# A change to a kernel

A Trainium2 kernel in raw Bass. Each change is traced through the code before it is run; then its result is given, and at the end why.

## The inputs

From the reference program:

~~~python
D_MODEL = 1024
BATCH = 1
SEQ = 512
DEPTH = 1
D_MIX = D_MODEL
HEAD_DIM = 64
RWKV_WIDTH = D_MIX // 2
SB_WIDTH = D_MIX - RWKV_WIDTH
RWKV_HEADS = RWKV_WIDTH // HEAD_DIM
SB_HEADS = SB_WIDTH // HEAD_DIM
DECAY_LORA = 64
ICLR_LORA = 64
SHIFT_COLS = 3 * RWKV_WIDTH + DECAY_LORA + ICLR_LORA
RWKV_COLS = SHIFT_COLS + RWKV_WIDTH
SB_COLS = 4 * SB_WIDTH
IN_COLS = RWKV_COLS + SB_COLS
Q_BLOCK = 128
NORM_EPS = 1e-6
GN_EPS = 64e-5
N_MIXERS = 4
CHUNK = 64
CONV_K = 5
PLE_DIM = 256
GDN_QK_HEADS = 8
GDN_V_HEADS = 16
GDN_HEAD_DIM = 128
GDN_KEY_WIDTH = GDN_QK_HEADS * GDN_HEAD_DIM
GDN_VAL_WIDTH = GDN_V_HEADS * GDN_HEAD_DIM
GDN_CONV_CH = 2 * GDN_KEY_WIDTH + GDN_VAL_WIDTH
GDN_IN = GDN_CONV_CH + GDN_VAL_WIDTH + 4 * GDN_V_HEADS
M2_D_INNER = 2 * D_MODEL
M2_HEAD_DIM = 64
M2_HEADS = M2_D_INNER // M2_HEAD_DIM
M2_GROUPS = 4
M2_HEADS_PER_GROUP = M2_HEADS // M2_GROUPS
M2_STATE = 128
M2_CONV_CH = M2_D_INNER + 2 * M2_GROUPS * M2_STATE
HG_EXPAND = 128
GLA_HEADS = 4
def setup_inputs(seed=0):
    out = dict(first_inputs(seed))
    for name, value in second_inputs(seed + 1).items():
        if name != "x":
            out[name + "_2"] = value
    return out
def setup_inputs(seed=0):
    import zlib
    import numpy as np
    out = dict(_drawn_inputs(seed))
    spreads = {}
    factors = {'decay_w2': 3.48,
     'k_k': 6.434,
     'k_a': 4.229,
     'rwkv_ln_w': 4.797,
     'rwkv_ln_b': 7.968,
     'sb_norm_g': 4.571,
     'gdn_norm_w_2': 5.218,
     'moe_b_group_2': 140.477,
     'moe_b_router_2': 18.805}
    for name, (base, spread) in spreads.items():
        noise = np.random.default_rng([zlib.crc32(name.encode()), seed]).standard_normal(out[name].shape)
        drawn = base * np.exp(spread * noise) if base else spread * noise
        out[name] = jnp.asarray(drawn.astype(out[name].dtype))
    for name, factor in factors.items():
        out[name] = (out[name] * factor).astype(out[name].dtype)
    return out
~~~

## The kernel

This version passes the check below. Parts that the changes do not touch are left out, as marked.

~~~python
from contextlib import ExitStack
import math
import numpy as np
import concourse.bass as bass
from concourse import mybir
F32 = mybir.dt.float32
U8 = mybir.dt.uint8
U32 = mybir.dt.uint32
I32 = mybir.dt.int32
ALU = mybir.AluOpType
ACT = mybir.ActivationFunctionType
X_AXIS = mybir.AxisListType.X
P = 128
SEQ, D = 512, 1024
NT = SEQ // P
ND = D // P
HD = 64
# ... lines 18 to 29 left out
LEVELS = 7
CLAMP = 80.0
LNCLAMP = 44.0
class Steps:
# ... lines 34 to 38 left out
    def step(self, name=None):
        self.k += 1
        if name is not None:
            self.names[name] = self.k
        n, self.owed = 1 + self.owed, 0
        return self.sem, self.unit * n
    def skip(self, name):
        self.k += 1
        self.names[name] = self.k
        self.owed += 1
# ... lines 49 to 55 left out
    def at(self, name, i=None):
        if "steps" in self.names or "per iteration" in self.names:
            return self.sem, self.value(self.names[name], i)
        return self.sem, self.value(self.names.get(name, 1), i)
# ... lines 60 to 77 left out
def build(nc, a, out, book):
# ... lines 79 to 89 left out
    ident = sb("ident", [P, P])
# ... lines 91 to 96 left out
    quad = sb("quad", [P, LEVELS - 1, 4, HD], U8)
# ... lines 98 to 106 left out
    ps = ctx.enter_context(nc.psum_tensor("ps", [P, 8, 512], F32))
# ... lines 108 to 175 left out
    def _(act):
        act.preload_act_table_set("natural_log_exp_and_others")
        for name, at, n in PARAMS:
# ... lines 179 to 185 left out
        act.wait_ge(*su_dve.at("c clamped"))
# ... lines 187 to 202 left out
    def _(pool):
# ... lines 204 to 211 left out
        keep(ident[:], GE[:], [[1, P]], ALU.is_ge, 0, -1)
        pool.nop().then_inc(*su_pool.step("ident"))
# ... lines 214 to 221 left out
        for e in range(2):
            er = slice(e * HD, e * HD + HD)
            link(pool.tensor_copy(identc[er, :], ident[er, er]))
        for lv in range(LEVELS - 1):
# ... lines 226 to 245 left out
    def _(pe):
        pe.wait_ge(*su_pool.at("ident"))
        pe.wait_ge(par_in, 16 * (len(PARAMS) + 4))
        pe.transpose(ps[:, 0, 0:61], prm[0:61, :], ident[0:61, 0:61])
        for h in range(2):
            pe.transpose(ps[:, 0, P + 80 * h:P + 80 * h + 80], cnv[0:80, h, :], ident[0:80, 0:80])\
# ... lines 252 to 261 left out
        for k in range(ND):
            for t in range(NT):
                mm = pe.transpose(ps[:, k, t * P:(t + 1) * P], xs[:, t, k * P:(k + 1) * P], ident[:])
# ... lines 265 to 267 left out
    def _(dve):
# ... lines 269 to 274 left out
        link(dve.tensor_scalar(ct[:, 0, :], par[:, PAR_C:PAR_C + 8], -CLAMP, None, ALU.max), "c clamped")
# ... lines 276 to 319 left out
    sig = take(2, SEQ)
# ... lines 321 to 340 left out
    Tc = take(2, NT, HD)
    TTc = take(2, NT, HD)
    Vc = take(2, NT, HD)
    HALF = (slice(0, HD), slice(HD, P))
# ... lines 345 to 367 left out
    rw_pe, rw_dve, rw_act, rw_pool = steps("rwkv_products"), steps("rwkv_vector"), steps("rwkv_scalar"), steps("rwkv_pool")
    lora_in, rw0_in, rw_in = sem("lora_in"), sem("rwkv_first_weights_in"), steps("rwkv_weights_in", 16)
    rw2_in = steps("rwkv_second_factors_in", 16)
    sb0_in, sb_in = sem("stick_first_weights_in"), steps("stick_weights_in", 16)
# ... lines 372 to 382 left out
    def _(sp):
# ... lines 384 to 392 left out
        sb_in.credit(sp)
        sp.wait_ge(*lo_pe.end())
        def body(n, last):
            for s in (rw_in, rw2_in, sb_in):
# ... lines 397 to 413 left out
            for j in range(4):
                sp.dma_start(wsb[:, :, j, :], w_in[:, :, bass.ds(n * -P + (sb_last - P + j * RW), P)]).then_inc(*sb_in.step("in"))
            sb_in.close()
        pairs_loop(sp, body)
    @runs("tensor")
    def _(pe):
        after(pe, SETUP)
        pe.wait_ge(lora_in, 16)
        for k in range(ND):
            mm = pe.matmul(ps[:, 0, :], wlora[:, k, :], hT[:, k, :], start=(k == 0), stop=(k == ND - 1))
        mm.then_inc(*lo_pe.step("z"))
        pe.wait_ge(rw0_in, 64)
        for j in range(4):
            for k in range(ND):
                mm = pe.matmul(ps[:, 1 + j, :], wq[:, k, j, :], hT[:, k, :], start=(k == 0), stop=(k == ND - 1))
            mm.then_inc(*lo_pe.step(f"proj {j}"))
        pe.wait_ge(sb0_in, 64)
        for j in range(2):
            for k in range(ND):
                mm = pe.matmul(ps[:, 5 + j, :], wsb[:, k, j, :], hT[:, k, :], start=(k == 0), stop=(k == ND - 1))
            mm.then_inc(*lo_pe.step(f"sb {j}"))
        lo_pe.close()
        NEXT = [(wsb, 0, "sb q"), (wsb, 1, "sb k"), (wq, 0, "proj 0"), (wq, 1, "proj 1"), (wq, 2, "proj 2"), (wq, 3, "projected")]
        KEPT = ["sb q", "sb k", "raw 0", "raw 1"]
        def next_products(n, lo, hi):
            for s in range(lo, hi):
                i, k = s // ND, s % ND
                w, j, name = NEXT[i]
                if k == 0 and i >= 2:
                    pe.wait_ge(*rw_act.at(KEPT[i - 2], n))
# ... lines 444 to 450 stand in the diff
            pe.wait_ge(*lo_act.end())
            pe.wait_ge(*lo_dve.end())
            pe.wait_ge(*lo_pool.end())
            pe.wait_ge(*rw_act.at("sb k", n - 1))
            for j in range(NT):
                for h in range(2):
                    r = slice(h * HD, h * HD + HD)
                    pe.matmul(ZP[h][:, OFF[j]:OFF[j] + WID[j]], qk[r, 1, j * P:(j + 1) * P], qk[r, 0, j * P:SEQ], start=(j < 3), stop=False)
            for h in range(2):
                for j in range(NT):
                    mm = pe.matmul(ZP[h][:, OFF[j]:OFF[j] + P], ident[:], NEG[:], start=False, stop=(j != 1))
                mm.then_inc(*rw_pe.step(f"sb z {h}"))
            pe.wait_ge(*rw_dve.at("var eps", n - 1))
            pe.wait_ge(*rw_act.at("raw 3", n - 1))
            pe.wait_ge(*rw2_in.at("in", n))
            for j in range(2):
# ... lines 467 to 473 stand in the diff
            pe.wait_ge(*rw_act.at("kk^2", n))
            pe.matmul(ps[:, 6, :], pairs[:], tmp2[:, 0, :], start=True, stop=True).then_inc(*rw_pe.step("kk sums"))
            def remainders(h):
                pe.wait_ge(*rw_dve.at(f"sb sp {h}", n))
                for j in range(NT):
                    o = OFF[j]
                    mm = pe.matmul(ZP[h][:, o:o + WID[j]], NGE2[:], spl[h][:, o:o + WID[j]], start=False, stop=(j == NT - 1),
                                   skip_group_check=True)
                    for i in range(j + 1, NT):
                        mm = pe.matmul(ZP[h][:, o + (i - j) * P:o + WID[j]], NON[:], spl[h][:, OFF[i]:OFF[i] + WID[i]],
                                       start=False, stop=(i == NT - 1), skip_group_check=True)
                mm.then_inc(*rw_pe.step(f"sb R {h}"))
            remainders(0)
            pe.wait_ge(*rw_act.at("sb g", n))
            for t in range(NT):
                for k in range(ND):
                    mm = pe.matmul(ps[:, 7, t * P:(t + 1) * P], hT[:, k, t * P:(t + 1) * P], wsb[:, k, 2, :],
                                   start=(k == 0), stop=(k == ND - 1))
            mm.then_inc(*rw_pe.step("sb v"))
            remainders(1)
            pe.wait_ge(*rw_dve.at("rkr", n))
            pe.matmul(ps[:, 6, :], pairs[:], tmp2[:, 1, :], start=True, stop=True).then_inc(*rw_pe.step("bonus sums"))
            pe.wait_ge(*rw_dve.at("factors", n))
            pe.wait_ge(*rw_pool.at("factors", n))
            pe.wait_ge(*rw_act.at("sb v", n))
            for c in range(NT):
                cs = slice(c * P, c * P + P)
                if c == 1:
                    pe.wait_ge(*rw_dve.at("bonus", n))
                if c >= 2:
                    pe.wait_ge(*rw_act.at(f"tok {c - 2}", n))
                for j, src in enumerate((BK[:, 0, cs], BK[:, 1, cs], rkv[:, 2, cs])):
                    mm = pe.transpose(ps[:, 7 - c % 2, j * P:(j + 1) * P], src, ident[:])
                mm.then_inc(*rw_pe.step(f"tok {c}"))
            pe.wait_ge(*rw_act.at("sb weights 1", n))
            for c in range(NT):
                cs = slice(c * P, c * P + P)
                if c >= 2:
                    pe.wait_ge(*rw_dve.at(f"Q 1 {c - 2}", n))
                for part in range(2):
                    for h in range(2):
                        r = slice(h * HD, h * HD + HD)
                        ar = AR[r, c, :, :].rearrange("p j t -> p (j t)")
                        mm = pe.matmul(ps[:, 2 * (c % 2) + h, 256 * part:256 * part + 256], BK[r, part, cs], ar, start=True, stop=True)
                        if part:
                            mm.then_inc(*rw_pe.step(f"Q {h} {c}"))
                for h in range(2):
                    r = slice(h * HD, h * HD + HD)
                    mm = pe.matmul(ps[:, 4 + h, cs], AR[r, c, 0, :], BK[r, 0, cs], start=True, stop=True)
                    if c == NT - 1:
                        mm.then_inc(*rw_pe.step(f"A {h}"))
# ... lines 525 to 535 stand in the diff
                        r = slice(h * HD, h * HD + HD)
# ... lines 537 to 542 stand in the diff
                    pe.wait_ge(*rw_dve.at(f"T {h} {lv - 1}", n))
                    pe.nop().then_inc(admitted, 1)
                    for c in range(NT):
                        if top:
                            mm = pe.matmul(ps[HALF[0], 1 + 3 * h, c * HD:(c + 1) * HD], N_[HALF[1], h, c, HALF[0]], TTc[HALF[1], h, c, :], start=True, stop=True)
                        else:
# ... lines 549 to 555 stand in the diff
                        mm.then_inc(*rw_pe.step("sb O"))
# ... lines 557 to 580 stand in the diff
                for h in range(2):
                    r = slice(h * HD, h * HD + HD)
                    pe.matmul(ps[:, 4 * h, 0:HD], AR[r, c, 0, :], S0[r, :], start=True, stop=False)
                    mm = pe.matmul(ps[:, 4 * h, 0:HD], Q[:, h, c, 2, :], tok[:, c, 2, r], start=False, stop=True)
# ... lines 585 to 591 stand in the diff
                    r = slice(h * HD, h * HD + HD)
                    mm = pe.matmul(ps[:, 1, r], TT_[:, h, c, :], RU[:, r], start=True, stop=True)
                mm.then_inc(*rw_pe.step(f"U {c}"))
                fill(c, 1)
                pe.wait_ge(*rw_act.at(f"U {c}", n))
                for h in range(2):
                    r = slice(h * HD, h * HD + HD)
                    pe.matmul(ps[r, 2, 0:HD], tok[:, c, 0, r], U[:, r], start=True, stop=False)
                    mm = pe.matmul(ps[r, 2, 0:HD], tok[:, c, 1, r], tok[:, c, 2, r], start=False, stop=True)
                mm.then_inc(*rw_pe.step(f"S1 {c}"))
                fill(c, 2)
                for h in range(2):
                    r = slice(h * HD, h * HD + HD)
                    pe.matmul(ps[r, 7, cs], U[:, r], Q[:, h, c, 1, :], start=True, stop=False)
                    pe.matmul(ps[r, 7, cs], tok[:, c, 2, r], Q[:, h, c, 3, :], start=False, stop=False)
                    mm = pe.matmul(ps[r, 7, cs], S0[r, :], AR[r, c, 1, :], start=False, stop=True)
                mm.then_inc(*rw_pe.step(f"Y {c}"))
                fill(c, 3)
            pe.wait_ge(*rw_act.at("Y", n))
            pe.matmul(ps[:, 7, :], pairs[:], ysb, start=True, stop=True).then_inc(*rw_pe.step("mean"))
            if not last:
                next_products(n, 40, 44)
            pe.wait_ge(*rw_act.at("Y dev^2", n))
            pe.matmul(ps[:, 7, :], pairs[:], ysq, start=True, stop=True).then_inc(*rw_pe.step("var"))
            if last:
                rw_pe.skip("projected")
                rw_pe.settle(pe)
            else:
                next_products(n, 44, 48)
# ... lines 621 to 623 left out
    def _(act):
# ... lines 625 to 628 left out
        S = lo_act
        act.wait_ge(*lo_pool.end())
        act.wait_ge(*lo_pe.at("z"))
        link(act.activation(loraraw[:, 1:SEQ + 1], ps[:, 0, :], ACT.Copy), "z")
        act.wait_ge(*lo_dve.at("clamped"))
# ... lines 634 to 636 left out
        for j in range(4):
            act.wait_ge(*lo_pe.at(f"proj {j}"))
            act.activation(mixraw[:, j, 1:SEQ + 1] if j < 3 else gpair, ps[:, 1 + j, :], ACT.Copy).then_inc(*lo_act.step())
        QSCALE = (HD ** -0.5, 1.0)
        for j in range(2):
            act.wait_ge(*lo_pe.at(f"sb {j}"))
            act.activation(qk[:, j, :], ps[:, 5 + j, :], ACT.Copy, scale=QSCALE[j]).then_inc(*lo_act.step())
        lo_act.close()
        S = rw_act
        rw_act.credit(act)
        def body(n, last):
            rw_act.begin(n)
            if last:
                first = 4
                act.wait_ge(*su_pool.at("zeros"))
                act.dma_start(yd[first * P:, :].rearrange("(p n) (c d) -> p (n c) d", p=P, d=256),
                              zeros[:].unsqueeze(1).to_broadcast([P, (NTAB - first) * (D // 256), 256])).then_inc(zeroed, 16)
            def logs(h):
                act.wait_ge(*rw_pe.at(f"sb z {h}", n))
                link(act.activation(wt[:, h, :], ZP[h], ACT.Abs))
                link(act.activation(wt[:, h, :], wt[:, h, :], ACT.Exp, scale=-1.0))
                link(act.activation(wt[:, h, :], wt[:, h, :], ACT.Ln, bias=1.0), f"sb ln {h}")
            def weights(h):
# ... lines 660 to 666 stand in the diff
            act.wait_ge(*rw_dve.at("k", n))
            act.activation(tmp2[:, 0, :], rkv[:, 1, :], ACT.Square, scale=pc[:, 5:6]).then_inc(*rw_act.step("kk^2"))
            logs(1)
            act.wait_ge(*rw_pe.at("sb g", n))
            act.activation(graw, ps[:, 7, :], ACT.Copy).then_inc(*rw_act.step("sb g"))
            act.wait_ge(*rw_dve.at("g clamped", n))
            link(act.activation(sg, sg, ACT.Exp, scale=-1.0))
            link(act.activation(sg, sg, ACT.Ln, bias=1.0))
            link(act.activation(sg, sg, ACT.Exp, scale=-1.0), "sigmoid g")
            act.wait_ge(*rw_dve.at("kk clamped", n))
            link(act.activation(kk, kk, ACT.Ln, scale=2.0 ** 24))
            act.activation(kk, kk, ACT.Exp, scale=-0.5, bias=lnshift[:, 0:1]).then_inc(*rw_act.step("kk rsqrt"))
            act.wait_ge(*rw_dve.at("centred", n))
            act.activation(fac[:, 0, :], mid, ACT.Exp, scale=-DECAY).then_inc(*rw_act.step())
            act.activation(E1, gsum, ACT.Exp, scale=-DECAY).then_inc(*rw_act.step())
            act.activation(E2, gsum, ACT.Exp, scale=DECAY).then_inc(*rw_act.step())
            act.activation(E3, E3, ACT.Exp, scale=-DECAY).then_inc(*rw_act.step("decays"))
            weights(0)
            act.wait_ge(*rw_pe.at("sb v", n))
            act.activation(vtok.rearrange("p t c -> p (t c)"), ps[:, 7, :], ACT.Copy).then_inc(*rw_act.step("sb v"))
            weights(1)
            for c in range(NT):
                act.wait_ge(*rw_pe.at(f"tok {c}", n))
                act.activation(tok[:, c, :, :].rearrange("p j t -> p (j t)"), ps[:, 7 - c % 2, 0:3 * P], ACT.Copy)\
                   .then_inc(*rw_act.step(f"tok {c}"))
            act.wait_ge(*rw_dve.at("sb g clamped", n))
            link(act.activation(sgs, sgs, ACT.Exp, scale=-1.0))
            link(act.activation(sgs, sgs, ACT.Ln, bias=1.0))
            link(act.activation(sgs, sgs, ACT.Exp, scale=-1.0), "sb sigmoid")
            for h in range(2):
                act.wait_ge(*rw_pe.at(f"A {h}", n))
                act.activation(N_[:, h, :, :].rearrange("p c t -> p (c t)"), ps[:, 4 + h, :], ACT.Copy)\
                   .then_inc(*rw_act.step(f"N {h}"))
            for lv in range(1, LEVELS):
                for h in range(2):
                    q = HALF[0] if lv == LEVELS - 1 else slice(0, P)
# ... lines 703 to 711 stand in the diff
                    act.activation(osq, ps[:, 7, :], ACT.Square).then_inc(*rw_act.step("sb O^2"))
            act.wait_ge(*rw_dve.at("sb sums eps", n))
            link(act.activation(osq, osq, ACT.Ln))
            act.activation(osq, osq, ACT.Exp, scale=-0.5).then_inc(*rw_act.step("sb rstd"))
            def keep(i, name):
                if last:
                    return rw_act.skip(name)
                act.wait_ge(*rw_pe.at(("sb q", "sb k", "proj 0", "proj 1", "proj 2", "projected")[i], n))
                src = ps[:, 5 + i % 2, :]
                if i < 2:
                    act.activation(qk[:, i, :], src, ACT.Copy, scale=QSCALE[i]).then_inc(*rw_act.step(name))
                elif i < 5:
                    act.activation(mixraw[:, i - 2, 1:SEQ + 1], src, ACT.Copy).then_inc(*rw_act.step(name))
                else:
                    act.activation(gpair, src, ACT.Copy).then_inc(*rw_act.step(name))
            act.wait_ge(*rw_dve.at("silu g", n))
            for c in range(NT):
                act.wait_ge(*rw_pe.at(f"RU {c}", n))
                act.activation(RU.rearrange("p (h t) -> p h t", h=2), ps[:, 0:5:4, 0:HD], ACT.Copy).then_inc(*rw_act.step(f"RU {c}"))
                act.wait_ge(*rw_pe.at(f"U {c}", n))
                if c:
                    act.wait_ge(*rw_pe.at(f"Y {c - 1}", n))
                act.activation(U, ps[:, 1, 0:P], ACT.Copy).then_inc(*rw_act.step(f"U {c}"))
                keep(c, ("sb q", "sb k", "raw 0", "raw 1")[c])
            act.wait_ge(*rw_pe.at(f"Y {NT - 1}", n))
            act.activation(ysb, ps[:, 7, :], ACT.Copy).then_inc(*rw_act.step("Y"))
# ... lines 738 to 750 left out
    def _(pool):
# ... lines 752 to 755 left out
        S = lo_pool
# ... lines 757 to 760 left out
        link(pool.memset(TT_[HALF[1], :, :, HALF[0]], 0.0))
# ... lines 762 to 766 left out
        def identity(S):
            pool.tensor_tensor(TTc.rearrange("p h c t -> p (h c) t"), repeat(identc[:], 2 * NT), repeat(ones[:, 0:HD], 2 * NT), ALU.mult)\
# ... lines 769 to 771 left out
        S = rw_pool
        rw_pool.credit(pool)
        def body(n, last):
# ... lines 775 to 781 left out
            for h in range(2):
                pool.wait_ge(*rw_dve.at(f"T {h} {LEVELS - 2}", n))
                for q in HALF:
                    link(pool.tensor_tensor(TT_[q, h, :, q], TTc[q, h, :, :], repeat(ones[q, 0:HD], NT), ALU.mult), f"TT {h}")
# ... lines 786 to 790 left out
    def _(dve):
        def link(ins, name=None):
            ins.then_inc(*S.step(name))
            dve.wait_ge(*S.last())
        def chunks(ap):
            return ap.rearrange("p (c t) -> p c t", c=NT)
        after(dve, SETUP)
        S = lo_dve
        dve.wait_ge(*lo_act.at("z"))
        mu = par[:, PAR_MULORA:PAR_MULORA + 1]
        link(dve.tensor_tensor(lora, loraraw[:, 0:SEQ], loraraw[:, 1:SEQ + 1], ALU.subtract))
        link(dve.scalar_tensor_tensor(out=lora, in0=lora, scalar=mu, in1=loraraw[:, 1:SEQ + 1], op0=ALU.mult, op1=ALU.add))
        link(dve.tensor_scalar(tmp2[0:HD, 0, :], lora[0:HD, :], -CLAMP / 2, None, ALU.max), "clamped")
        dve.wait_ge(*lo_act.at("exp"))
        link(dve.tensor_scalar(lora[0:HD, :], tmp2[0:HD, 0, :], 2.0, -1.0, ALU.mult, ALU.add))
        lo_dve.close()
        S = rw_dve
        rw_dve.credit(dve)
        def body(n, last):
            rw_dve.begin(n)
            dve.wait_ge(*lo_pool.end())
            dve.tensor_scalar(sbg, par[:, bass.ds(n * -1 + (PAR_SBG + NPAIR - 1), 1)], 1.0, None, ALU.mult).then_inc(*rw_dve.step())
            link(dve.tensor_scalar(pc[:, 0:10], par[:, bass.ds(n + PAR_PAIR, 10, 4)], 1.0, None, ALU.mult))
# ... lines 814 to 820 stand in the diff
                   .then_inc(*rw_dve.step(f"sb sp {h}"))
            for j in (1, 0, 2):
                if j == 1:
                    dve.wait_ge(*lo_act.end())
                dve.wait_ge(*rw_act.at(f"raw {j}", n - 1))
                link(dve.tensor_tensor(rkv[:, j, :], mixraw[:, j, 0:SEQ], mixraw[:, j, 1:SEQ + 1], ALU.subtract))
                link(dve.scalar_tensor_tensor(out=rkv[:, j, :], in0=rkv[:, j, :], scalar=pc[:, j:j + 1],
                                              in1=mixraw[:, j, 1:SEQ + 1], op0=ALU.mult, op1=ALU.add),
                     "k" if j == 1 else None)
                if j == 1:
                    softplus(0)
            dve.wait_ge(*rw_act.at("raw 3", n - 1))
            dve.tensor_scalar(sg, gpair, -LNCLAMP, None, ALU.max).then_inc(*rw_dve.step("g clamped"))
            dve.wait_ge(*rw_act.at("sigmoids", n))
            for c in range(NT):
                cs = slice(c * P, c * P + P)
                dve.tensor_tensor_scan(gsum[:, cs], ones[:], sig[:, 0, cs], 0.0, ALU.mult, ALU.add).then_inc(*rw_dve.step())
            dve.wait_ge(*rw_dve.last())
            link(dve.tensor_copy(mid, chunks(gsum)[:, :, HD - 1]))
            link(dve.tensor_tensor(chunks(gsum), chunks(gsum), bcast(mid, P), ALU.subtract))
            link(dve.tensor_tensor(E3, gsum, sig[:, 0, :], ALU.subtract), "centred")
            dve.wait_ge(*rw_pe.at("kk sums", n))
            link(dve.tensor_scalar(kk, ps[:, 6, :], 1e-24, None, ALU.max), "kk clamped")
            softplus(1)
            link(dve.tensor_scalar(tmp2[:, 0, :], sig[:, 1, :], -1.0, pc[:, 6:7], ALU.add, ALU.mult))
            dve.wait_ge(*rw_act.at("kk rsqrt", n))
            link(dve.scalar_tensor_tensor(out=kk, in0=rkv[:, 1, :], scalar=pc[:, 5:6], in1=kk, op0=ALU.mult, op1=ALU.mult))
            link(dve.scalar_tensor_tensor(out=rkv[:, 1, :], in0=tmp2[:, 0, :], scalar=1.0, in1=rkv[:, 1, :],
                                          op0=ALU.add, op1=ALU.mult), "k'")
            link(dve.scalar_tensor_tensor(out=tmp2[:, 1, :], in0=rkv[:, 0, :], scalar=pc[:, 7:8], in1=rkv[:, 1, :],
                                          op0=ALU.mult, op1=ALU.mult), "rkr")
            dve.wait_ge(*rw_act.at("decays", n))
            dve.scalar_tensor_tensor(out=AR[:, :, 0, :], in0=chunks(kk), scalar=-1.0, in1=chunks(E3),
                                     op0=ALU.mult, op1=ALU.mult).then_inc(*rw_dve.step())
            link(dve.tensor_tensor(BK[:, 0, :], kk, sig[:, 1, :], ALU.mult))
            dve.tensor_tensor(BK[:, 0, :], BK[:, 0, :], E2, ALU.mult).then_inc(*rw_dve.step("factors"))
            link(dve.tensor_tensor(fac[:, 1, 0:3], chunks(E1)[:, 0:3, P - 1], fac[:, 0, 1:4], ALU.mult))
            dve.wait_ge(*rw_pe.at("bonus sums", n))
            link(dve.tensor_tensor(bonus, ps[:, 6, :], rkv[:, 2, :], ALU.mult), "bonus")
            dve.wait_ge(*rw_act.at("sb g", n))
            dve.tensor_scalar(sgs, graw, -LNCLAMP, None, ALU.max).then_inc(*rw_dve.step("sb g clamped"))
            for c in range(NT):
                for h in range(2):
                    dve.wait_ge(*rw_pe.at(f"Q {h} {c}", n))
                    dve.tensor_tensor(Q[:, h, c, :, :].rearrange("p j t -> p (j t)"), ps[:, 2 * (c % 2) + h, :],
                                      maskQ.rearrange("p j t -> p (j t)"), ALU.mult).then_inc(*rw_dve.step(f"Q {h} {c}"))
            dve.wait_ge(*rw_pool.at("identity", n - 1))
            dve.wait_ge(*rw_dve.last())
            for h in range(2):
# ... lines 870 to 875 stand in the diff
                for h in range(2):
                    dve.wait_ge(*rw_pe.at(f"TT {h} {lv}", n))
                    hold(dve).then_inc(*rw_dve.step())
                    if lv < LEVELS - 1:
                        dve.copy_predicated(TTc[:, h, :, :], repeat(quad[:, lv, 0, :], NT), ps[:, 3 + 3 * h, 0:NT * HD].rearrange("p (c t) -> p c t", c=NT))\
                           .then_inc(*rw_dve.step(f"T {h} {lv}"))
# ... lines 882 to 887 stand in the diff
                if lv == 5:
                    dve.wait_ge(*rw_pe.at("sb O sums", n))
                    dve.wait_ge(*rw_act.at("sb O^2", n))
                    dve.tensor_scalar(osq, ps[:, 0, :], 1.0 / HD, NORM_EPS, ALU.mult, ALU.add).then_inc(*rw_dve.step("sb sums eps"))
            link(dve.memset(S0, 0.0), "S0 0")
            for c in range(NT - 1):
                dve.wait_ge(*rw_pe.at(f"S1 {c}", n))
                link(dve.tensor_tensor(S1, ps[:, 2, 0:HD], S0, ALU.add))
                dve.wait_ge(*rw_pe.at(f"Y {c}", n))
                link(dve.tensor_scalar(S0, S1, fac[:, 1, c:c + 1], None, ALU.mult), f"S0 {c + 1}")
                if c == 0:
                    dve.wait_ge(*rw_act.at("sb rstd", n))
                    link(dve.scalar_tensor_tensor(out=osb, in0=osb, scalar=sbg, in1=osq, op0=ALU.mult, op1=ALU.mult))
                    dve.tensor_tensor(yT[:, bass.ds(n * -1 + (2 * NPAIR - 1), 1), :].rearrange("p a (i b) -> p (a i) b", b=NT),
                                      osb.rearrange("p (b i) -> p i b", b=NT), sgs.rearrange("p (i b) -> p i b", b=NT), ALU.mult)\
                       .then_inc(*rw_dve.step())
            dve.wait_ge(*rw_pe.at("mean", n))
            link(dve.scalar_tensor_tensor(out=ysb, in0=ps[:, 7, :], scalar=-1.0 / HD, in1=ysb, op0=ALU.mult, op1=ALU.add),
                 "Y dev")
            dve.wait_ge(*rw_pe.at("var", n))
            link(dve.tensor_scalar(ysq, ps[:, 7, :], 1.0 / HD, GN_EPS, ALU.mult, ALU.add), "var eps")
            dve.wait_ge(*rw_act.at("rstd", n))
            link(dve.tensor_tensor(ysb, ysb, ysq, ALU.mult))
# ... lines 911 to 930 left out
    def _(pe):
# ... lines 932 to 941 left out
        for k in range(ND):
            for t in range(NT):
                mm = pe.transpose(ps[:, k, t * P:(t + 1) * P], xtok[:, t, k * P:(k + 1) * P], ident[:])
# ... lines 945 to 947 left out
    def _(act):
# ... lines 949 to 957 left out
        for k in range(ND):
            act.wait_ge(*o1_pe.at(f"x^T {k}"))
            act.activation(hT[:, k, :], ps[:, k, :], ACT.Copy).then_inc(*o1_act.step(f"hT {k}"))
# ... lines 961 to 1032 left out
    last = Stage(steps("last_head_products"), steps("last_head_vector"), steps("last_head_scalar"),
                 ago=Stage(loop.pe, loop.dve, loop.act, LOOPS - 1))
# ... lines 1035 to 1092 left out
    def _(pe):
# ... lines 1094 to 1156 left out
        def solved(s, st):
            cc = blocks(st)
            if st == 0:
                pe.wait_ge(*s.ago.dve.at(f"T 1 {LEVELS - 1}", s.ago.i))
# ... lines 1161 to 1198 left out
        def v_tokens(s, scan):
# ... lines 1200 to 1205 left out
            for c in range(NT):
                cs = slice(c * P, c * P + P)
                for e in range(2):
                    mm = pe.transpose(ps[:, 7 - c // 2, 256 * (c % 2) + P * e:256 * (c % 2) + P * e + P], cv[:, 2 + e, cs], ident[:])
            mm.then_inc(*s.pe.step("v tokens"))
        def k_tokens(s):
            pe.wait_ge(*s.act.at("v tokens", s.i))
            for c in range(NT):
                cs = slice(c * P, c * P + P)
                mm = pe.transpose(ps[:, 6, cs], cv[:, 1, cs], ident[:])
            mm.then_inc(*s.pe.step("k tokens"))
        def y_columns(s, tokens):
# ... lines 1218 to 1220 left out
            for e in range(2):
                for c in range(NT):
                    mm = pe.transpose(ps[:, 7 - e, c * P:(c + 1) * P], oacc[:, c, e, :], ident[:])
                mm.then_inc(*s.pe.step(f"o^T {e}"))
        def levels(s, scan):
            for g in range(2):
# ... lines 1227 to 1230 left out
                for m in range(8):
                    for q in HALF:
                        mm = pe.matmul(small(3 * g + 2, m)[q, :], Nn[q, 2 * g + m // 4, m % 4, q], ident[q, q], start=True, stop=True)
                mm.then_inc(*s.pe.step(f"N^T {g}"))
            for lv in range(1, LEVELS):
                top = lv == LEVELS - 1
                for st in range(3):
                    if st < 2:
# ... lines 1239 to 1244 left out
                        if top:
                            for m in (0, 2, 1, 3, 4, 6, 5, 7):
                                to, of = HALF if m % 4 < 2 else HALF[::-1]
                                mm = pe.matmul(small(3 * g, m)[to, :], Nn[of, 2 * g + m // 4, m % 4, to], TTgc[of, g, m, :], start=True, stop=True)
                        else:
                            for m in range(8):
                                for q in HALF:
                                    mm = pe.matmul(small(3 * g, m)[q, :], Nn[q, 2 * g + m // 4, m % 4, q], TTgc[q, g, m, :], start=True, stop=True)
                        mm.then_inc(*s.pe.step(f"V {g} {lv}"))
                        if top:
                            for m in (0, 2, 1, 3, 4, 6, 5, 7):
                                q = HALF[m % 4 // 2]
                                mm = pe.matmul(small(3 * g + 1, m)[q, :], TTgc[q, g, m, :], ident[q, q], start=True, stop=True)
                            mm.then_inc(*s.pe.step(f"Tt {g} {lv}"))
                    if st:
                        g = st - 1
                        pe.wait_ge(*s.act.at(f"T {g} {lv}" if top else f"V {g} {lv}", s.i))
                        if not top:
                            pe.wait_ge(*s.dve.at(f"turned {g} {lv}", s.i))
                        pe.nop().then_inc(admitted, 1)
                        for m in (0, 2, 1, 3, 4, 6, 5, 7):
                            for q in (HALF[m % 4 // 2],) if top else HALF:
# ... lines 1267 to 1272 left out
                if lv == LEVELS - 2 and scan:
# ... lines 1274 to 1346 left out
    def _(act):
        def link(ins, S, name=None):
# ... lines 1349 to 1351 left out
        S = ab_act
        act.wait_ge(*ab_pe.at("ab"))
        link(act.activation(ab.rearrange("p t c -> p (t c)"), ps[:, 0, 0:256], ACT.Copy), S, "ab")
# ... lines 1355 to 1365 left out
        for d in range(2):
            r = slice(32 * d, 32 * d + 32)
            link(act.activation(gcT[r, :], ps[r, 2 + d, :], ACT.Copy), S, "rows")
        ab_act.close()
        def centre(s, j):
            act.wait_ge(*s.pe.at("projected" if PLACE[j] == 3 else f"proj {j}", s.i))
            act.wait_ge(*s.dve.at("columns", s.i))
            act.activation(cv[:, j, :], ps[:, 6 + PLACE[j] % 2, :], ACT.Copy, scale=taps[:, TAPS // 2, j:j + 1])\
               .then_inc(*s.act.step(f"centre {j}"))
        def sigmoid(s, j):
            act.wait_ge(*s.dve.at(f"clamped {j}", s.i))
# ... lines 1377 to 1395 left out
        def keep_v(s, st):
# ... lines 1397 to 1399 left out
            act.activation(fl(vn), ps[:, 0, :], ACT.Copy).then_inc(*s.act.step(f"v' {st}"))
        def scaled_q(s, st):
# ... lines 1402 to 1404 left out
            for b in range(4):
                act.activation(qs[:, b, :], ps[:, 2, b * P:(b + 1) * P], ACT.Copy, scale=pcg[:, 3, cc[b // 2], b:b + 1])\
                   .then_inc(*s.act.step(f"qS {st}"))
        def identity(s):
            act.wait_ge(*s.dve.at("silu 3", s.i))
            act.wait_ge(*s.dve.at("unit 0", s.i))
            act.activation(TTgc.rearrange("p g m t -> p (g m) t"), repeat(identc[:], 16), ACT.Copy).then_inc(*s.act.step("identity"))
        def keep_z(s, half):
# ... lines 1413 to 1415 left out
            act.activation(zr[:, 2 * half:2 * half + 2, :].rearrange("p t c -> p (t c)"), ps[:, 7 - half, :], ACT.Copy)\
               .then_inc(*s.act.step(f"z raw {half}"))
        def sigmoid_z(s, k):
            act.wait_ge(*(s.act.at(("z exp", "z ln")[k - 1], s.i) if k else s.dve.at("z clamped", s.i)))
# ... lines 1420 to 1430 left out
        def keep_y(s, e):
            act.wait_ge(*s.pe.at(f"o^T {e}", s.i))
            at = slice(2 * LOOPS + e, 2 * LOOPS + e + 1) if s.i is None else bass.ds(s.i * 2 + e, 1)
            act.activation(yT[:, at, :].rearrange("p a t -> p (a t)"), ps[:, 7 - e, :], ACT.Copy).then_inc(*s.act.step(f"y {e}"))
        def levels(s, scan):
# ... lines 1436 to 1438 left out
            act.activation(qkc, cv[:, 0:2, :], ACT.Copy).then_inc(*s.act.step("q k"))
            for lv in range(1, LEVELS):
                if lv == LEVELS - 1 and scan:
                    for e in (1, 0):
                        keep_y(s, e)
                for g in range(2):
                    act.wait_ge(*s.pe.at(f"V {g} {lv}", s.i))
                    act.activation(Vgc[:, g, :, :].rearrange("p m t -> p (m t)"), ps[:, 3 * g, :], ACT.Copy).then_inc(*s.act.step(f"V {g} {lv}"))
                    if lv == LEVELS - 1:
                        act.wait_ge(*s.pe.at(f"Tt {g} {lv}", s.i))
                        act.activation(Tgc[:, g, :, :].rearrange("p m t -> p (m t)"), ps[:, 3 * g + 1, :], ACT.Copy).then_inc(*s.act.step(f"T {g} {lv}"))
# ... lines 1450 to 1454 left out
                if lv == 1:
                    act.wait_ge(*s.pe.at("v tokens", s.i))
                    act.activation(vtk.rearrange("p c e t -> p (c e t)").rearrange("p (b t) -> p b t", b=2)[:, 0, :], ps[:, 7, :], ACT.Copy)\
                       .then_inc(*s.act.step())
                    act.activation(vtk.rearrange("p c e t -> p (c e t)").rearrange("p (b t) -> p b t", b=2)[:, 1, :], ps[:, 6, :], ACT.Copy)\
                       .then_inc(*s.act.step("v tokens"))
                if lv == 2:
# ... lines 1462 to 1464 left out
                    act.activation(ktok.rearrange("p c t -> p (c t)"), ps[:, 6, :], ACT.Copy).then_inc(*s.act.step("k tokens"))
# ... lines 1466 to 1538 left out
    def _(pool):
        after(pool, OUT1)
        pool.wait_ge(*ab_pe.at("ab"))
        for c in range(NT):
            for rows_, b0, cols in ((HALF[1], 0, HALF[0]), (HALF[0], 2, HALF[1])):
# ... lines 1544 to 1547 left out
    def _(dve):
        def link(ins, S, name=None):
# ... lines 1550 to 1552 left out
        S = ab_dve
# ... lines 1554 to 1593 left out
        def convolve(s, j):
# ... lines 1595 to 1602 left out
            dve.tensor_scalar(ctmp[:, j, :], cv[:, j, :], -LNCLAMP, None, ALU.max).then_inc(*s.dve.step(f"clamped {j}"))
# ... lines 1604 to 1645 left out
        def output(s, st):
# ... lines 1647 to 1650 left out
            for d in range(2):
# ... lines 1652 to 1654 left out
                elif st < NT // 2:
# ... lines 1656 to 1660 left out
        def z_clamped(s):
            for half in range(2):
                dve.wait_ge(*s.act.at(f"z raw {half}", s.i))
            dve.tensor_scalar(zg, zr, -LNCLAMP, None, ALU.max).then_inc(*s.dve.step("z clamped"))
# ... lines 1665 to 1691 left out
        def put_blocks(s, g, lv):
# ... lines 1693 to 1695 left out
            if lv < LEVELS - 2:
                dve.wait_ge(*s.dve.at(f"T {g} {lv}", s.i))
                dve.transpose(Tgc[:, g, :, :].rearrange("p m t -> p (m t)"), TTgc[:, g, :, :].rearrange("p m t -> p (m t)"))\
                   .then_inc(*s.dve.step(f"turned {g} {lv + 1}"))
        def levels(s, scan):
# ... lines 1701 to 1708 left out
            for lv in range(1, LEVELS):
                for g in range(2):
                    dve.wait_ge(*s.pe.at(f"T {g} {lv}", s.i))
                    if lv < LEVELS - 1:
                        put_blocks(s, g, lv)
                        continue
                    for d in range(2):
                        q, b0 = HALF[d], slice(2 * d, 2 * d + 2)
                        for c in range(2):
                            dve.tensor_tensor(TTg[q, 2 * g + c, b0, HALF[1 - d]], tiles4(ps[:, 3 * g + 2, :])[q, c, b0, :],
# ... lines 1719 to 1729 left out
                if lv == LEVELS - 2:
                    for g in range(2):
                        dve.wait_ge(*s.dve.at(f"T {g} {lv}", s.i))
                        for q in HALF:
# ... lines 1734 to 1830 left out
    both = take(NT, NEXP)
# ... lines 1832 to 1911 left out
    def _(pe):
# ... lines 1913 to 1927 left out
        for t in range(NT + 1):
            if t < NT:
                pe.wait_ge(*o2_dve.at(f"x2 {t}"))
                for k in range(ND):
                    mm = pe.transpose(ps[:, 2 * t + k // 4, P * (k % 4):P * (k % 4) + P], xtok[:, t, k * P:(k + 1) * P], ident[:])
# ... lines 1933 to 1939 left out
        for k in range(2):
            for t in range(NT):
                mm = pe.transpose(ps[:, 1 + k, t * P:(t + 1) * P], ptok[:, t, k * P:(k + 1) * P], ident[:])
# ... lines 1943 to 1957 left out
    def _(act):
        after(act, GDN)
        for t in range(NT + 1):
            if t < NT:
                rsqrt_of(act, o2_dve, o2_act, t, "x2")
            if t:
                u = t - 1
                act.wait_ge(*o2_pe.at(f"x^T {u}"))
                act.activation(hT[:, :, u * P:(u + 1) * P], ps[:, 2 * u:2 * u + 2, :].rearrange("p b (k c) -> p (b k) c", k=4), ACT.Copy)\
                   .then_inc(*o2_act.step(f"hT {u}"))
        act.wait_ge(*o2_pe.at("p^T"))
        act.activation(pT, ps[:, 1:3, :], ACT.Copy).then_inc(*o2_act.step())
# ... lines 1970 to 2155 left out
        S = ex["pool"]
# ... lines 2157 to 2167 left out
    def _(pe):
        def turn(b):
            for k in range(ND):
                mm = pe.transpose(ps[:, k // 4, P * (k % 4):P * (k % 4) + P], xg[:, b, :].rearrange("p (c k) -> p k c", k=ND)[:, k, :], ident[:])
            return mm
        n_it = iterations(pe)
        S = ex["pe"]
# ... lines 2175 to 2179 left out
        with pe.Fori(0, n_it) as i:
            S.begin(i)
            for b in range(2):
# ... lines 2183 to 2195 left out
                for f in range(2):
                    mm = pe.transpose(ps[:, 4, f * P:(f + 1) * P], gh[:, b, 0:HID].rearrange("p (c f) -> p f c", f=2)[:, f, :], ident[:])
# ... lines 2198 to 2209 left out
    def _(act):
        def turned(b, S, name):
            for c in range(2):
                act.activation(xgT[:, b, 4 * c:4 * c + 4, :].rearrange("p k t -> p (k t)"), ps[:, c, :], ACT.Copy).then_inc(*S.step(name))
# ... lines 2214 to 2220 left out
        turned(0, ex0["act"], "xg^T 0")
        ex0["act"].close()
        S = ex["act"]
# ... lines 2224 to 2227 left out
        with act.Fori(0, n_it) as i:
            S.begin(i)
            for b in range(2):
                o = 1 - b
                act.wait_ge(*ex["dve"].at(f"clamped {b}", i))
                sigmoid(b, S, f"sigmoid {b}")
                act.wait_ge(*ex["pe"].at(f"xg^T {o}", i))
                turned(o, S, f"xg^T {o}")
                act.wait_ge(*ex["pe"].at(f"h^T {b}", i))
                act.activation(hgT[:, b, :, :].rearrange("p f t -> p (f t)"), ps[:, 4, 0:2 * P], ACT.Copy).then_inc(*S.step(f"h^T {b}"))
# ... lines 2238 to 2243 left out
    def _(dve):
# ... lines 2245 to 2250 left out
        S = ex["dve"]
        S.credit(dve)
        with dve.Fori(0, n_it) as i:
            S.begin(i)
            for b in range(2):
                dve.wait_ge(*ex["pe"].at(f"gate {b}", i))
                dve.wait_ge(*S.last())
                dve.tensor_scalar(gh[:, b, 0:HID], ps[:, 2, 0:HID], -LNCLAMP, None, ALU.max).then_inc(*S.step(f"clamped {b}"))
# ... lines 2259 to 2306 left out
    def _(pe):
# ... lines 2308 to 2315 left out
        def turn_x(t):
            pe.wait_ge(*fin_dve.at(f"x3 {t}"))
            pe.wait_ge(*fin_act.at(f"xT {t - 1}" if t else f"proj {NT - 1}"))
            for k in range(ND):
                mm = pe.transpose(ps[:, 6 + k // 4, P * (k % 4):P * (k % 4) + P], xtok[:, t, k * P:(k + 1) * P], ident[:])
# ... lines 2321 to 2323 left out
        for t in range(NT):
            b0 = 2 * (t % 3)
            pe.wait_ge(*fin_act.at(f"xT {t}"))
            if t >= 3:
                pe.wait_ge(*fin_dve.at(f"clamped {t - 3}"))
            for h in range(2):
# ... lines 2330 to 2334 left out
                elif t < NT - 1:
# ... lines 2336 to 2338 left out
    def _(act):
# ... lines 2340 to 2343 left out
        for t in range(NT):
            act.wait_ge(*fin_pe.at(f"proj {t}"))
            act.activation(pproj[:, t, :].rearrange("p (h c) -> p h c", h=2), ps[:, 2 * t:2 * t + 2, :], ACT.Copy)\
               .then_inc(*fin_act.step(f"proj {t}"))
        def keep_x(t):
            act.wait_ge(*fin_pe.at(f"x^T {t}"))
            act.activation(xT[:, t, :, :].rearrange("p k c -> p (k c)").rearrange("p (h c) -> p h c", h=2), ps[:, 6:8, :], ACT.Copy)\
               .then_inc(*fin_act.step(f"xT {t}"))
        def sigmoid_x(t):
            act.wait_ge(*fin_dve.at(f"clamped {t}"))
# ... lines 2354 to 2369 left out
    def _(dve):
# ... lines 2371 to 2373 left out
        def clamp_gate(t):
# ... lines 2375 to 2377 left out
            link(dve.tensor_scalar(s.rearrange("p (h c) -> p h c", h=2), ps[:, b0:b0 + 2, :], -LNCLAMP, None, ALU.max), f"clamped {t}")
# ... lines 2379 to 2441 left out
~~~

## The check

Each version is built for the chip and then run in the instruction-level simulator with its race detector on. The run must end, and the outputs must be finite and agree with the reference within bounds. A version can fail by a data race, a semaphore race, a deadlock, NaN or inf, wrong values, a read of memory that it has not written, or a refusal by the build. The simulator fills memory that was never written with NaN and refuses most reads of bytes that still belong to an earlier tile. The race detector takes semaphore waits and drains, with what follows from them, as order. Queue order serves between TensorE's matmuls and transposes, except in the row-tile case below; on another engine it does not order a compute instruction's write after an earlier compute instruction's read, whatever the distance. It also counts as data races, when nothing orders them, two engines on one PSUM bank and 32-partition quadrant, reads included; two matmuls from different row tiles of one tiling mode into one bank and quadrant; and two Pool instructions in which different Q7 cores both read or both write the same 16 partitions, the cores being counted from each operand's start partition. A wait on an engine's compute instruction covers its earlier compute instructions. Most reads of SBUF or PSUM bytes last written under another tensor's name are refused, padding included.

## Change 1, to the kernel above

~~~diff
--- before.py
+++ after.py
@@ -444,7 +444,7 @@
                 mm = pe.matmul(ps[:, 5 + i % 2, :], w[:, k, j, :], hT[:, k, :], start=(k == 0), stop=(k == ND - 1))
                 if k == ND - 1:
                     mm.then_inc(*rw_pe.step(name))
-        SLOT = [0, 3, 5, 8, 10]
+        SLOT = [0, 2, 4, 6, 8]
         rw_pe.credit(pe)
         def body(n, last):
             rw_pe.begin(n)
@@ -467,7 +467,7 @@
                 r = slice(j * HD, j * HD + HD)
                 mm = pe.matmul(ps[:, 7 - j, :], w2a2[r, :], lora[r, :], start=True, stop=True)
                 mm.then_inc(*rw_pe.step("decay a"))
-            pe.wait_ge(*rw_dve.at("sig clamped", n))
+            pe.wait_ge(*rw_dve.at("sig clamped 0", n))
             for k in range(ND):
                 mm = pe.matmul(ps[:, 7, :], wsb[:, k, 3, :], hT[:, k, :], start=(k == 0), stop=(k == ND - 1))
             mm.then_inc(*rw_pe.step("sb g"))
@@ -525,11 +525,16 @@
             pe.wait_ge(*rw_dve.at(f"Q 1 {NT - 1}", n))
             for h in range(2):
                 pe.wait_ge(*rw_act.at(f"N {h}", n))
-            def flipped(h, name, halves=HALF):
+            def flipped(h, name):
+                q = HALF[0]
                 for c in range(NT):
-                    for q in halves:
-                        mm = pe.matmul(ps[q, 2 + 3 * h, c * HD:(c + 1) * HD], TTc[q, h, c, :], ident[q, q], start=True, stop=True)
+                    mm = pe.matmul(ps[q, 2, (NT * h + c) * HD:(NT * h + c + 1) * HD], TTc[q, h, c, :], ident[q, q], start=True, stop=True)
                 mm.then_inc(*rw_pe.step(name))
+            def among_levels(lo, hi):
+                if not last:
+                    next_products(n, lo, hi)
+                elif hi == ND:
+                    rw_pe.skip(NEXT[0][2])
             def attended(js):
                 for j in js:
                     for h in range(2):
@@ -537,6 +542,9 @@
                         mm = pe.matmul(ps[r, 7, j * P:SEQ], vtok[:, j, r], wt[:, h, OFF[j]:OFF[j] + WID[j]], start=(j == 0),
                                        stop=(j == NT - 1))
                 return mm
+            if not last:
+                pe.wait_ge(*sb_in.at("in", n))
+            among_levels(0, 2)
             for lv in range(1, LEVELS):
                 top = lv == LEVELS - 1
                 for h in range(2):
@@ -549,7 +557,8 @@
                             for q in HALF:
                                 mm = pe.matmul(ps[q, 1 + 3 * h, c * HD:(c + 1) * HD], N_[q, h, c, q], TTc[q, h, c, :], start=True, stop=True)
                     mm.then_inc(*rw_pe.step(f"V {h} {lv}"))
-                    flipped(h, f"T {h} {lv}", HALF[0:1] if top else HALF)
+                    if top:
+                        flipped(h, f"T {h} {lv}")
                 if lv < 3:
                     mm = attended((0, 1) if lv == 1 else (2, 3))
                     if lv == 2:
@@ -557,24 +566,31 @@
                 if lv == 5:
                     pe.wait_ge(*rw_act.at("sb O^2", n))
                     pe.matmul(ps[:, 0, :], pairs[:], osq, start=True, stop=True).then_inc(*rw_pe.step("sb O sums"))
+                if top:
+                    among_levels(6, 7)
                 for h in range(2):
-                    pe.wait_ge(*rw_act.at(f"T {h} {lv}", n))
+                    pe.wait_ge(*rw_act.at(f"T {h} {lv}" if top else f"V {h} {lv}", n))
+                    if not top:
+                        pe.wait_ge(*rw_dve.at(f"turned {h} {lv}", n))
                     pe.nop().then_inc(admitted, 1)
                     for c in range(NT):
                         for q in HALF[0:1] if top else HALF:
                             mm = pe.matmul(ps[q, 3 + 3 * h, c * HD:(c + 1) * HD], Tc[q, h, c, :], Vc[q, h, c, :], start=True, stop=True)
                     mm.then_inc(*rw_pe.step(f"TT {h} {lv}"))
+                if lv in (3, 4, 5):
+                    among_levels(lv - 1 if lv < 5 else 4, lv if lv < 5 else 6)
+            among_levels(7, ND)
             for h in range(2):
                 pe.wait_ge(*rw_dve.at(f"T {h} {LEVELS - 1}", n))
                 pe.wait_ge(*rw_pool.at(f"TT {h}", n))
             pe.wait_ge(*rw_dve.at("sb sums eps", n))
             def fill(c, slot):
                 if last:
-                    for s in range(10 * c + SLOT[slot], 10 * c + SLOT[slot + 1]):
+                    for s in range(ND + 8 * c + SLOT[slot], ND + 8 * c + SLOT[slot + 1]):
                         if s % ND == ND - 1:
                             rw_pe.skip(NEXT[s // ND][2])
                 else:
-                    next_products(n, 10 * c + SLOT[slot], 10 * c + SLOT[slot + 1])
+                    next_products(n, ND + 8 * c + SLOT[slot], ND + 8 * c + SLOT[slot + 1])
             for c in range(NT):
                 cs = slice(c * P, c * P + P)
                 pe.wait_ge(*rw_dve.at(f"S0 {c}", n))
@@ -585,7 +601,6 @@
                 mm.then_inc(*rw_pe.step(f"RU {c}"))
                 if c == 0 and not last:
                     pe.wait_ge(*rw_in.at("in", n))
-                    pe.wait_ge(*sb_in.at("in", n))
                 fill(c, 0)
                 pe.wait_ge(*rw_act.at(f"RU {c}", n))
                 for h in range(2):
@@ -660,7 +675,7 @@
                 act.wait_ge(*rw_pe.at(f"sb R {h}", n))
                 act.activation(wt[:, h, :], ZP[h], ACT.Exp).then_inc(*rw_act.step(f"sb weights {h}"))
             logs(0)
-            act.wait_ge(*rw_dve.at("sig clamped", n))
+            act.wait_ge(*rw_dve.at("sig clamped 1", n))
             link(act.activation(sig, sig, ACT.Exp, scale=-1.0))
             link(act.activation(sig, sig, ACT.Ln, bias=1.0))
             link(act.activation(sig, sig, ACT.Exp, scale=-1.0), "sigmoids")
@@ -703,9 +718,10 @@
                     act.wait_ge(*rw_pe.at(f"V {h} {lv}", n))
                     act.activation(Vc[q, h, :, :].rearrange("p c t -> p (c t)"), ps[q, 1 + 3 * h, 0:NT * HD], ACT.Copy)\
                        .then_inc(*rw_act.step(f"V {h} {lv}"))
-                    act.wait_ge(*rw_pe.at(f"T {h} {lv}", n))
-                    act.activation(Tc[q, h, :, :].rearrange("p c t -> p (c t)"), ps[q, 2 + 3 * h, 0:NT * HD], ACT.Copy)\
-                       .then_inc(*rw_act.step(f"T {h} {lv}"))
+                    if lv == LEVELS - 1:
+                        act.wait_ge(*rw_pe.at(f"T {h} {lv}", n))
+                        act.activation(Tc[q, h, :, :].rearrange("p c t -> p (c t)"), ps[q, 2, NT * HD * h:NT * HD * (h + 1)], ACT.Copy)\
+                           .then_inc(*rw_act.step(f"T {h} {lv}"))
                 if lv == 3:
                     act.wait_ge(*rw_pe.at("sb O", n))
                     act.activation(osb, ps[:, 7, :], ACT.Copy).then_inc(*rw_act.step("sb O"))
@@ -814,7 +830,7 @@
             dve.wait_ge(*rw_pe.at("decay a", n))
             for j in range(2):
                 dve.tensor_scalar(sig[:, j, :], ps[:, 7 - j, :], pc[:, 3 + j:4 + j], -LNCLAMP, ALU.add, ALU.max)\
-                   .then_inc(*rw_dve.step("sig clamped"))
+                   .then_inc(*rw_dve.step(f"sig clamped {j}"))
             def softplus(h):
                 dve.wait_ge(*rw_act.at(f"sb ln {h}", n))
                 dve.scalar_tensor_tensor(out=spl[h], in0=ZP[h], scalar=0.0, in1=wt[:, h, :], op0=ALU.max, op1=ALU.add)\
@@ -870,6 +886,12 @@
                 hold(dve).then_inc(*rw_dve.step())
                 for q in HALF:
                     dve.copy_predicated(TTc[q, h, :, :], repeat(quad[q, 0, 0, :], NT), Q[q, h, :, 0, q]).then_inc(*rw_dve.step(f"T {h} 0"))
+            def turned(lv):
+                for h in range(2):
+                    dve.wait_ge(*rw_dve.at(f"T {h} {lv - 1}", n))
+                    dve.transpose(Tc[:, h, :, :].rearrange("p c t -> p (c t)"), TTc[:, h, :, :].rearrange("p c t -> p (c t)"))\
+                       .then_inc(*rw_dve.step(f"turned {h} {lv}"))
+            turned(1)
             dve.wait_ge(*rw_act.at("sigmoid g", n))
             link(dve.tensor_tensor(sg, sg, gpair, ALU.mult), "silu g")
             for lv in range(1, LEVELS):
@@ -882,6 +904,8 @@
                     else:
                         dve.tensor_copy(TT_[HALF[0], h, :, HALF[1]], ps[HALF[0], 3 + 3 * h, 0:NT * HD].rearrange("p (c t) -> p c t", c=NT))\
                            .then_inc(*rw_dve.step(f"T {h} {lv}"))
+                if lv < LEVELS - 2:
+                    turned(lv + 1)
                 if lv == 2:
                     dve.wait_ge(*rw_act.at("sb sigmoid", n))
                     dve.tensor_tensor(sgs, sgs, graw, ALU.mult).then_inc(*rw_dve.step())
~~~

### Trace

1. The diff in order.
 - SLOT changes from [0,3,5,8,10] to [0,2,4,6,8].
 - PE before "sb g" (bank 7) now waits on "sig clamped 0".
 - `flipped` now writes only partitions 0-63 of bank 2, columns (4h+c)*64. Before, it wrote banks 2 and 5.
 - `among_levels` is new and runs next_products steps 0..7 (bank 5) inside the levels. The sb_in wait moves ahead of the levels.
 - `flipped` runs only at lv 6. At the other levels PE waits on ACT "V h lv" and DVE "turned h lv".
 - `fill` starts at ND + 8c.
 - ACT waits on "sig clamped 1". It copies Tc only at lv 6, from bank 2 columns 256h..256h+255.
 - DVE gives the two clamps separate names, and `turned` transposes TTc into Tc for lv 1..5.

2. Clamp names. DVE j=0 reads bank 7 and j=1 reads bank 6. PE writes "sb g" into bank 7 after clamp 0, so the read of that bank is over. PE next writes bank 6 at "kk sums", after ACT "kk^2". ACT had waited on "sig clamped 1" before that, so the chain covers bank 6. ACT reads all of sig after clamp 1, and a wait on that instruction covers clamp 0.

3. SLOT counts. `among_levels` calls for n not last are (0,2), then lv 3 (2,3), lv 4 (3,4), lv 5 (4,6), lv 6 (6,7), then (7,8). That is 0..7, with no gap. `fill` for c=0 covers 8..15 and for c=3 covers 32..39, followed by 40..44 and 44..48. The total is 48. On the last trip, `among_levels(7, ND)` skips "sb q" at the same place in the order where step 7 increments it. `fill` skips at s%8==7, namely s=15, 23, 31 and 39. The step numbering therefore agrees between trips.

4. Does a product wait for an ACT copy that comes later? At s=16 (c=1) PE waits on ACT "sb q", which is keep(0) at c=0 and needs step 7. At s=24 (c=2) it waits on "sb k", which is keep(1) at c=1 and needs s=15. At s=32 (c=3) it waits on "raw 0", which is keep(2) and needs s=23. At s=40 it waits on "raw 1", keep(3), which needs s=31. There is no cycle.

5. The moved sb_in wait. The weights wsb j=0..3 come by SP DMA. The lines that say what SP waits for first are left out. The last printed PE reads of wsb are "sb g" and "sb v", both before the levels, so a cycle is not shown.

6. Bank 5 during the levels. "A 1" wrote bank 5 and ACT "N 1" read it. `pe.wait_ge(*rw_act.at(f"N {h}", n))` precedes among_levels(0,2). The levels otherwise use banks 1 and 4 (V), 3 and 6 (TT), 7 (attended), 0 (sums) and 2 (flipped). The group open in bank 5 is not disturbed, because `first_mm` clears only its own bank.

7. Is a 32x32 block transpose the right value? The Trainium skill on the Vector engine says that its transpose works on independent 32x32 blocks. After level lv the blocks of T have side 2^(lv+1): 2 after level 0 and 32 after level 4. `turned` makes the operand for levels 1..5, and the last one reads the state after level 4, with side 32. Zero blocks off the diagonal stay zero. Level 6 needs side 64 and uses the matmul path. The values are right.

8. Order on Tc and TTc. turned(1) on the next trip overwrites Tc read by PE "TT h 6"; DVE waited on `TT {h} {lv}` at lv 6 of the earlier trip. turned(lv+1) follows DVE's wait on "TT h lv", which ends the PE reads. Its own input waits on "T h lv". The next copy_predicated into TTc waits on "TT h lv+1", which PE issues after "turned h lv+1", so the transpose's read is finished. ACT's write of Tc at lv 6 waits on PE "T h 6", behind "TT h 5", and PE had waited on "turned h 5". Both buffers are ordered.

9. Bank 2 at entry to lv 6. Its last users are the Q products, read by DVE with `Q 1 {NT - 1}` awaited before the levels. In the scan, "S1 0" writes bank 2 after PE waited on ACT "T h 6". Both ends are covered.

10. Bank 2 between h=0 and h=1 at lv 6. PE for h=0 waits on DVE "T 0 5", issues "V 0 6" into bank 1, then flipped(0) into `ps[q, 2, 0:256]` on partitions 0-63, signalled "T 0 6". ACT waits on "V 0 6", copies it, waits on "T 0 6", then reads `ps[q, 2, 0:256]`, partitions 0-63. Meanwhile PE for h=1 does `pe.wait_ge(*rw_dve.at(f"T {h} {lv - 1}", n))`, that is "T 1 5", issues "V 1 6" into bank 4, then flipped(1) into `ps[q, 2, 256:512]`, partitions 0-63. Does any wait put flipped(1) after ACT's read?

11. The candidates: DVE "T 1 5" depends on PE "TT 1 5", which depends on ACT "V 1 5" and "turned 1 5". None of these depends on ACT's lv 6 work. The nop on `admitted` is an increment by PE, not a wait. `among_levels(6, 7)` comes after both h and holds no wait for i=0. The wait on ACT "T 0 6" stands in the second h loop, after flipped(1). Nothing orders the two.

12. The columns differ, but the Trainium skill on PSUM states that two engines on one bank and 32-partition quadrant collide even at disjoint columns. Here quadrants 0 and 1 of bank 2 have a TensorE write beside a ScalarE read. The former code used bank 2 for h=0 and bank 5 for h=1.

13. Weighing. The missing order in step 10 exists on each trip, and a detector that works from waits would see it whatever the timing. The hidden SP waits of step 5 are only an unknown. The forecast is a data race in PSUM bank 2, between PE "T 1 6" and ACT's copy of "T 0 6".

Verdict before the run: it fails with a data race (chance of passing: 4 in 100).

### Result

The version failed with a data race.

~~~text
PsumBankConflict: PSUM bank conflict (core 0): Activation READ(ps) and the earlier PE WRITE(ps) both use PSUM bank 2, partitions 0-31, and nothing orders them: the earlier instruction is PE instruction #424 and engine Activation is only synchronized with PE instructions through #416.
Prior Instruction I-1092 :  PE Matmult out=[dt.float32@ps_set+1472:[[4096, 64], [1, 64]]] in=[dt.float32@ident_set:[[128, 64], [1, 64]], dt.float32@arena_set+17760:[[20480, 64], [1, 64]]] start_tensor_calc=True stop_tensor_calc=True tile_size=(64, 64) tile_position=(0, 0)  update:S[rwkv_products]++1
Current Instruction I-11450 : ACT Activation wait:S[rwkv_products]>=R[Activation_tmp_11447] out=[dt.float32@arena_set+16800:[[20480, 64], [1, 256]]] in=[dt.float32@ps_set+1024:[[4096, 64], [1, 256]], 0, 1, 0] func=ActivationFunctionType.Copy  update:S[rwkv_scalar]++1
~~~

## Trying a fix

Steps 10 to 12 found this fault. The Activation read at `ps_set+1024` is the copy of "T 0 6"; the PE write at `ps_set+1472` is a `flipped(1)` matmul, #424 against #416. The two halves need separate banks again, and bank 5 now holds products.

~~~diff
--- before.py
+++ after.py
@@ -529,5 +529,5 @@
                 q = HALF[0]
                 for c in range(NT):
-                    mm = pe.matmul(ps[q, 2, (NT * h + c) * HD:(NT * h + c + 1) * HD], TTc[q, h, c, :], ident[q, q], start=True, stop=True)
+                    mm = pe.matmul(ps[q, 2 + 5 * h, c * HD:(c + 1) * HD], TTc[q, h, c, :], ident[q, q], start=True, stop=True)
                 mm.then_inc(*rw_pe.step(name))
             def among_levels(lo, hi):
@@ -721,5 +721,5 @@
                     if lv == LEVELS - 1:
                         act.wait_ge(*rw_pe.at(f"T {h} {lv}", n))
-                        act.activation(Tc[q, h, :, :].rearrange("p c t -> p (c t)"), ps[q, 2, NT * HD * h:NT * HD * (h + 1)], ACT.Copy)\
+                        act.activation(Tc[q, h, :, :].rearrange("p c t -> p (c t)"), ps[q, 2 + 5 * h, 0:NT * HD], ACT.Copy)\
                            .then_inc(*rw_act.step(f"T {h} {lv}"))
                 if lv == 3:
~~~

`flipped(1)` moves to bank 7, so it no longer shares a bank with the copy of "T 0 6". PE waited on "sb O^2" at level 5, after ACT's last printed read of bank 7, and waits on ACT "T 1 6" before "Y 0" writes there again. Step counts stay unchanged. The remaining risk is a left-out user of bank 7 or a second fault on later trips, such as an arena overlap with the earlier write of `Tc`; both look unlikely. Chance of passing: 87 in 100.

The patched version passed the check.

The patch cures the fault: the two halves use different banks, and bank 7's earlier reads and later writes are ordered around its use. The pass shows that the check's rules are met; no chip was tried. The patch takes back only the packing of both halves into bank 2: bank 5 stays free for the products, no wait is added, and only columns 0 to 255 of bank 7 are taken. A PE wait on ACT "T 0 6" before `flipped(1)` was another place to mend, with less overlap allowed.

## Why change 1 failed

The Trainium skill on PSUM decides the case: two engines are kept apart by bank and 32-partition quadrant, whatever the columns. Before the change, `2 + 3 * h` in both engines' lines gave each half its own bank, so no wait was needed.

By the skill, overlap in time raises `PSUM_COLLISION` on a chip, and colliding reads mostly get wrong data. No chip run shows whether these two overlap in time.

The trace in hindsight. Steps 10 to 12 decided it and hold. Step 5 words one point wrongly: the last printed PE reads of wsb are not "sb g" and "sb v", because `next_products` also reads wsb (j = 0 and 1, s = 0 to 15), in the `among_levels` calls and in the `fill` calls with c = 0. Those reads follow the `sb_in` wait and use the new weights, so the point about a cycle is not changed. Step 5 rested on left-out SP lines. The patched version keeps the moved `sb_in` wait, the clamp names and the `turned` transposes, so its pass settles those doubts as far as the check reaches.

To carry over. When a change packs two halves that had separate PSUM banks into disjoint columns of one bank, look for an order between one engine's access to either half and another engine's access to the other half, reads included, counting by bank and 32-partition quadrant. Here the missing order was between ScalarE's read of the first half and TensorE's write of the second.
